# A change to a kernel

A Trainium2 kernel in raw Bass. Each change is traced through the code before it is run; then its result is given, and at the end why.

## The inputs

From the reference program:

~~~python
D_MODEL = 1024
BATCH = 1
SEQ = 1024
DEPTH = 2
GRID_W = 64
CTX_LEN = 256
N_MIXERS = 2
N_LAYERS_A = (DEPTH + 1) // 2
N_LAYERS_B = DEPTH // 2
N_MOD = 6
NA_HEADS = 16
NA_HEAD_DIM = D_MODEL // NA_HEADS
WIN_H = 8
WIN_W = 16
LRU_WIDTH = D_MODEL
LRU_BLOCKS = 4
LRU_BLOCK_W = LRU_WIDTH // LRU_BLOCKS
CONV_W = 4
LRU_C = 8.0
N_GROUPS = 4
EXPERTS_PER_GROUP = 8
N_EXPERTS = N_GROUPS * EXPERTS_PER_GROUP
TOP_K = 2
EXPERT_FF = 512
MOE_BLOCK = 128
EPS = 1e-6
kernel_name = "hybrid_na_rglru_hmoe_dit"
_drawn_inputs = setup_inputs
def setup_inputs(seed: int = 0) -> dict:
    key = jax.random.key(seed)
    ks = jax.random.split(key, 32)
    D = D_MODEL
    f32 = jnp.float32
    def nrm(k, shape, s):
        return jax.random.normal(k, shape, f32) * s
    u = jax.random.uniform(ks[17], (N_LAYERS_B, 2, LRU_WIDTH), f32, minval=0.9, maxval=0.999)
    return {
        "x": nrm(ks[0], (BATCH, SEQ, D), 1.0),
        "c": nrm(ks[1], (BATCH, D), 1.0),
        "ctx": nrm(ks[2], (BATCH, CTX_LEN, D), 1.0),
        "c_ctx": nrm(ks[3], (D,), 1.0),
        "ada_w": nrm(ks[4], (DEPTH, D, N_MOD * D), D ** -0.5),
        "ada_b": nrm(ks[5], (DEPTH, N_MOD * D), 0.02),
        "norm_g": 1.0 + nrm(ks[6], (DEPTH, 2, D), 0.02),
        "na_w_qkv": nrm(ks[7], (N_LAYERS_A, D, 3 * D), D ** -0.5),
        "na_b_qkv": nrm(ks[8], (N_LAYERS_A, 3 * D), 0.02),
        "na_rpb": nrm(ks[9], (N_LAYERS_A, NA_HEADS, 2 * WIN_H - 1, 2 * WIN_W - 1), 0.5),
        "na_w_o": nrm(ks[10], (N_LAYERS_A, D, D), D ** -0.5),
        "na_b_o": nrm(ks[11], (N_LAYERS_A, D), 0.02),
        "lru_w_in": nrm(ks[12], (N_LAYERS_B, D, 2 * LRU_WIDTH), D ** -0.5),
        "lru_b_in": nrm(ks[13], (N_LAYERS_B, 2 * LRU_WIDTH), 0.02),
        "lru_conv_w": nrm(ks[14], (N_LAYERS_B, CONV_W, LRU_WIDTH), CONV_W ** -0.5),
        "lru_conv_b": nrm(ks[15], (N_LAYERS_B, LRU_WIDTH), 0.02),
        "lru_w_gate": nrm(ks[16], (N_LAYERS_B, 2, 2, LRU_BLOCKS, LRU_BLOCK_W, LRU_BLOCK_W), LRU_BLOCK_W ** -0.5),
        "lru_b_gate": nrm(ks[18], (N_LAYERS_B, 2, 2, LRU_WIDTH), 0.02),
        "lru_lambda": jnp.log(u) - jnp.log1p(-u),
        "lru_w_o": nrm(ks[19], (N_LAYERS_B, LRU_WIDTH, D), LRU_WIDTH ** -0.5),
        "lru_b_o": nrm(ks[20], (N_LAYERS_B, D), 0.02),
        "moe_w_group": nrm(ks[21], (DEPTH, D, N_GROUPS), D ** -0.5),
        "moe_b_group": nrm(ks[22], (DEPTH, N_GROUPS), 0.01),
        "moe_w_expert": nrm(ks[23], (DEPTH, N_GROUPS, D, EXPERTS_PER_GROUP), D ** -0.5),
        "moe_b_expert": nrm(ks[24], (DEPTH, N_GROUPS, EXPERTS_PER_GROUP), 0.01),
        "moe_w1": nrm(ks[25], (DEPTH, N_EXPERTS, D, EXPERT_FF), D ** -0.5),
        "moe_w3": nrm(ks[26], (DEPTH, N_EXPERTS, D, EXPERT_FF), D ** -0.5),
        "moe_w2": nrm(ks[27], (DEPTH, N_EXPERTS, EXPERT_FF, D), EXPERT_FF ** -0.5),
        "final_g": 1.0 + nrm(ks[28], (D,), 0.02),
    }
def setup_inputs(seed=0):
    import zlib
    import numpy as np
    out = dict(_drawn_inputs(seed))
    spreads = {}
    factors = {'lru_b_gate': 6.827, 'lru_b_o': 4.926, 'moe_b_expert': 4.04, 'final_g': 2.714}
    for name, (base, spread) in spreads.items():
        noise = np.random.default_rng([zlib.crc32(name.encode()), seed]).standard_normal(out[name].shape)
        drawn = base * np.exp(spread * noise) if base else spread * noise
        out[name] = __import__('jax').numpy.asarray(drawn.astype(out[name].dtype))
    for name, factor in factors.items():
        out[name] = (out[name] * factor).astype(out[name].dtype)
    return out
~~~

## The kernel

This version passes the check below. Parts that the changes do not touch are left out, as marked.

~~~python
from contextlib import ExitStack
import numpy as np
import concourse.bass as bass
from concourse import mybir
F32 = mybir.dt.float32
F32R = mybir.dt.float32r
I32 = mybir.dt.int32
ALU = mybir.AluOpType
ACT = mybir.ActivationFunctionType
AX = mybir.AxisListType.X
P = 128
D = 1024
KD = D // P
L = 1024
C = 256
N = L + C
NTL, NTC = L // P, C // P
NT = NTL + NTC
# ... lines 19 to 21 left out
HEADS, HD = 16, 64
PAIRS = HEADS // 2
WIN_H, WIN_W = 8, 16
GROUPS, EPG = 4, 8
EXPERTS = GROUPS * EPG
FF = 512
KF = FF // P
NR = GROUPS + EXPERTS
STRIP = 32
# ... lines 31 to 36 stand in the diff
MAGIC = 12582912.0
C_IOT = EPG
C_TOK = C_IOT + ITEMS
C_PERM = C_TOK + NT
C_K31 = C_PERM + EXPERTS
C_ALL = C_K31 + EXPERTS
NMOD = 6
EPS = 1e-6
# ... lines 45 to 59 left out
def row_to_all(ap_1d, n):
    return bass.AP(tensor=ap_1d.tensor, offset=ap_1d.offset, ap=[[0, P], [1, n]])
def expand(ap, *spots):
    dims = [list(d) for d in ap.ap]
    for place, size in spots:
        dims.insert(place, [0, size])
    return bass.AP(tensor=ap.tensor, offset=ap.offset, ap=dims)
def program(nc, A, out):
    root = ExitStack()
    with root:
        def sbuf(stack, name, shape, dt=F32):
            return stack.enter_context(nc.sbuf_tensor(name, shape, dt))
# ... lines 72 to 76 left out
        def gather_sem(name):
            return root.enter_context(nc.semaphore(name))
        def semaphores_anew():
            nums = sorted(s.num for s in taken)
            first = [n for n in nums if n - 1 not in nums]
            last = [n for n in nums if n + 1 not in nums]
# ... lines 83 to 94 left out
        PS = root.enter_context(nc.psum_tensor("PS", [P, 8, 512], F32))
        banks = lambda a, n: flat(PS[:, a:a + n, :])
        ident = sbuf(root, "ident", [P, P])
        ones = sbuf(root, "ones", [P, P])
        ltri = sbuf(root, "ltri", [P, P])
        epst = sbuf(root, "epst", [P, 1])
        cst, qcol = sbuf(root, "cst", [P, C_ALL]), sbuf(root, "qcol", [P, 1])
# ... lines 102 to 109 left out
        LOCAL = 3 * P
# ... lines 111 to 132 left out
        def modulation(hT, first, room):
            slab, qT, kT, VT, V, bq, mask, sl_in, w_ps, w_used, m_out, mo = first
            with ExitStack() as st:
# ... lines 136 to 161 left out
                with nc.Block() as block:
                    @block.sync
                    def _(sp):
# ... lines 165 to 183 left out
                    def _(g):
                        g.memset(ones[:, :], 1.0).then_inc(k_id, 1)
                        g.memset(epst[:, :], EPS).then_inc(k_id, 1)
                        g.memset(ident[:, :], 0.0).then_inc(k_id, 1)
                        g.wait_ge(k_id, 3)
                        g.affine_select(out=ident[:, :], in_=ident[:, :], compare_op=ALU.not_equal, fill=1.0,
                                        base=0, pattern=[[-1, P]], channel_multiplier=1).then_inc(k_done, 1)
                        g.affine_select(out=ltri[:, :], in_=ones[:, :], compare_op=ALU.is_gt, fill=0.0,
                                        base=0, pattern=[[1, P]], channel_multiplier=-1).then_inc(k_done, 1)
                        for q in range(4):
                            g.wait_ge(k_done, q + 2)
                            g.memset(qcol[32 * q:32 * q + 32, :], float(q)).then_inc(k_done, 1)
                        g.wait_ge(k_done, 6)
                        g.iota(csi[:, 0:EPG], pattern=[[-1, EPG]], base=EPG, channel_multiplier=0).then_inc(k_io, 1)
                        g.iota(csi[:, C_IOT:C_IOT + ITEMS], pattern=[[1, ITEMS]], base=0, channel_multiplier=0).then_inc(k_io, 1)
                        g.iota(csi[:, C_TOK:C_TOK + NT], pattern=[[P, NT]], base=0, channel_multiplier=1).then_inc(k_io, 1)
                        for o in range(2):
                            g.iota(csi[:, C_PERM + o:C_PERM + EXPERTS:2], pattern=[[-1 if o else 1, EPG], [2 * EPG, 2]],
                                   base=o * (2 * EPG - 1), channel_multiplier=0).then_inc(k_io, 1)
                        g.iota(csi[:, C_K31:C_ALL], pattern=[[-1, EXPERTS]], base=EXPERTS - 1, channel_multiplier=0).then_inc(k_io, 1)
# ... lines 204 to 226 left out
                    def _(a):
# ... lines 228 to 248 left out
                        a.sem_inc(w_used, 1)
# ... lines 250 to 273 left out
                    def _(v):
# ... lines 275 to 299 left out
                        v.tensor_copy(cst[:, :], csi[:, :]).then_inc(k_cst, 1)
# ... lines 301 to 330 left out
                        for g in range(NG):
# ... lines 332 to 335 left out
                            for j in range(QT):
                                q = slice(32 * j, 32 * j + 2)
                                v.tensor_tensor(mo[g % 2][q, :], PS[q, g % 2, :], ab[q, g % 2, :], ALU.add).then_inc(m_ready, 1)
# ... lines 339 to 352 left out
                    def _(t):
# ... lines 354 to 369 left out
                        def turn(n):
# ... lines 371 to 435 left out
        def attention(hT, OT, first):
            slab, qT0, kT0, VT, V0, bq, mask, sl_in, w_ps, w_used, m_out, mo = first
            with ExitStack() as st:
# ... lines 439 to 441 left out
                tab = [[sbuf(st, f"rpb_tab{b}{j}", [P, 2 * LOCAL]) for j in range(2)] for b in range(2)]
# ... lines 443 to 449 left out
                a_passed, v_passed, sp_passed = (sem(f"at_{x}_passed") for x in ("act", "dve", "sp"))
# ... lines 451 to 455 left out
                def whole(t, j):
                    (l0, nl), (c0, nc_) = place(t, j)
                    return l0, nl + nc_
# ... lines 459 to 464 left out
                with nc.Block() as block:
                    @block.sync
                    def _(sp):
                        def load_pair(h, first=False):
                            if not first:
                                for m, last_use in ((2, ("V", 4)), (1, ("K", 4)), (0, ("Q", 4))):
                                    sp.wait_ge(w_ps, NU * (h - 1) + USE[last_use] + 1)
                                    sp.sem_inc(sp_passed, 1)
                                    sp.dma_start(slab[m][:, :, :], slab_of(bass.ds(h, 1), m)).then_inc(sl_in[m], 16)
                            for j in range(2):
                                if not first:
                                    sp.wait_ge(bt_ok, 4 * (h - 1) + 2 * j + 2)
                                    sp.sem_inc(sp_passed, 1)
                                sp.dma_start(raw[j][:, :], A["rpb_t"][bass.ds(2 * h + j, 1)].rearrange("o p n -> (o p) n")
                                             ).then_inc(rb_in[j], 16)
                        def clear_slots(h):
                            n, rows = SLOTS // PAIRS, 74
                            dst = ys_d[bass.ds(h * n, n), :].rearrange("(i p) d -> p i d", p=rows)
                            sp.dma_start(dst, expand(zero[0:rows, :], (1, n // rows))).then_inc(cl_ok, 16)
# ... lines 484 to 491 left out
                    def _(g):
                        g.memset(zero[:, :], 0.0).then_inc(zr_ok, 1)
                        def table(h, hp, j, first):
# ... lines 495 to 497 left out
                            for w in range(2):
                                g.tensor_tensor(tab[hp][j][:, w * LOCAL:(w + 1) * LOCAL], mask[:, w, :], raw[j][:, :],
                                                ALU.subtract).then_inc(bt_ok, 1)
# ... lines 501 to 512 left out
                    def _(a):
                        a.sem_inc(oe_ok, 1)
                        def evac(h, hp, i):
# ... lines 516 to 519 left out
                            a.sem_inc(a_passed, 1)
# ... lines 521 to 536 left out
                        def pair(h, hp, last):
                            for t in range(NT):
# ... lines 539 to 550 left out
                                a.sem_inc(a_passed, 1)
# ... lines 552 to 558 left out
                    def _(v):
# ... lines 560 to 564 left out
                        def least(h, hp, t, link):
                            for j in range(2):
# ... lines 567 to 576 left out
                                v.sem_inc(v_passed, 1)
# ... lines 578 to 598 left out
                    def _(pe):
                        def scores(h, hp, t):
                            q = qT[hp][:, t * P:(t + 1) * P]
                            tiles = local_tiles(t)
                            for ctx in (True, False):
                                for j in range(2):
                                    rows = slice(j * HD, (j + 1) * HD)
# ... lines 606 to 665 left out
        def projection(l, nt, Z, w_o, b_o, RL):
            n_pairs = nt // 2
            with ExitStack() as st:
# ... lines 669 to 679 left out
                nm = lambda s: sem(f"{s}_p{l}")
                wo_in = [nm(f"wo_in{h}") for h in range(2)]
                wr_in, rows_in, rows_ok, bg_ok = nm("wr_in"), nm("rows"), nm("gain"), nm("bg")
# ... lines 683 to 687 left out
                with nc.Block() as block:
                    @block.sync
                    def _(sp):
# ... lines 691 to 694 left out
                        sp.dma_start(bo[:, :], row_to_all(b_o, D)).then_inc(rows_in, 16)
# ... lines 696 to 705 left out
                        sp.dma_start(rbias[:, GROUPS:NR], row_to_all(A["moe_b_expert"][l, 0, :], EXPERTS)).then_inc(wr_in, 16)
# ... lines 707 to 714 left out
                        if nt > NTL:
                            for j in range(2):
                                sp.wait_ge(x1_ok, NTL + j - 1)
                                load_x(j, A["ctx"][0, j * P:(j + 1) * P, :])
                    @block.gpsimd
                    def _(g):
# ... lines 721 to 731 left out
                    def _(v):
                        v.wait_ge(rows_in, 128)
# ... lines 734 to 738 left out
                        def tile(n, j, w, first=False):
# ... lines 740 to 749 left out
                            v.sem_inc(sum_ok, 1)
# ... lines 751 to 759 left out
                        def logits(n):
                            v.wait_ge(rt_ok, n + 1)
                            dst = RL[:, bass.ds(n, 1), :].rearrange("p o n -> p (o n)")
                            v.tensor_tensor(dst, PS[:, 6, 0:NR], rbias[:, :], ALU.add).then_inc(rl_ok, 1)
# ... lines 764 to 776 left out
                    def _(a):
                        def tile(n, j, rows, first=False):
                            a.wait_ge(x1_ok, n + 1)
                            a.dma_start(x1_d[rows, :], x1[j][:, :]).then_inc(x_out[j], 16)
# ... lines 781 to 785 left out
                            a.dma_start(h2_d[rows, :], hb[j][:, :]).then_inc(h_out[j], 16)
# ... lines 787 to 803 left out
                    def _(t):
                        def product(n):
                            if n >= 2:
                                t.wait_ge(x1_ok, n - 1)
                            for h in range(2):
                                if n == 0:
                                    t.wait_ge(wo_in[h], 16)
                                for k in range(KD):
                                    mm = t.matmul(PS[:, 2 * (n % 2) + h, :], Z[:, k, n * P:(n + 1) * P],
                                                  wo[:, k, h * 512:(h + 1) * 512], start=(k == 0), stop=(k == KD - 1))
                            mm.then_inc(op_ok, 1)
                        def route(n):
# ... lines 816 to 818 left out
                            for k in range(KD):
                                mm = t.matmul(PS[:, 6, 0:NR], ht[n % 2][:, k, :], wr[:, k, :], start=(k == 0), stop=(k == KD - 1))
# ... lines 821 to 824 left out
                            if n + 1 < nt:
                                product(n + 1)
                            if n:
                                route(n - 1)
                            transposes(t, n, n % 2, hb, h_ok, 4, ev_ok, tr_ok)
                        route(nt - 1)
        def moe(l, nt, RL, tabs, ng):
            dst, w01 = tabs
# ... lines 833 to 840 stand in the diff
                                      (("xT", QD), ("th", P), ("u", P), ("hid", P), ("hidT", P)))
                y = [sbuf(st, f"y_{l}{h}", [P, D]) for h in range(2)]
                carved, room = [0], flat(wt[WBUF - 1][:, :, :])
                def T(*shape):
                    n = int(np.prod(shape))
                    ap = room[:, carved[0]:carved[0] + n]
                    carved[0] += n
                    assert carved[0] <= NCH * CHUNK
                    names = "abcd"[:len(shape)]
                    return ap.rearrange(f"p ({' '.join(names)}) -> p {' '.join(names)}", **dict(zip(names, shape)))
                gl, el, m4 = T(nt, GROUPS), T(nt, GROUPS, EPG), T(nt, GROUPS)
                e8, m8, oh0, oh1 = T(nt, EPG), T(nt, EPG), T(nt, EPG), T(nt, EPG)
                gmax, gsum, best, v0, v1 = (T(nt) for _ in range(5))
                goh = T(nt, GROUPS)
# ... lines 855 to 869 stand in the diff
                g_in = [gather_sem(f"rows{j}_m{l}") for j in range(DEEP)]
                ib_ok, xT_ok, th_ok, u_ok, hid_ok, hT_ok, y_ok = (nm(x) for x in ("ib", "xT", "tanh", "u", "hid", "hidT", "y"))
                passed, a_passed, sp_passed = nm("passed"), nm("act_passed"), nm("sp_passed")
                io8, iot, tok = cst[:, 0:EPG], cst[:, C_IOT:C_IOT + ITEMS], cst[:, C_TOK:C_TOK + nt]
                perm, k31 = cst[:, C_PERM:C_PERM + EXPERTS], cst[:, C_K31:C_K31 + EXPERTS]
                w13v, w2v = A["w13"][l], A["w2s"][l]
                h2v = h2_d.rearrange("n (q c) -> (n q) c", q=4)
                UP, DOWN = 3, 4
                most = dict(min_val=1, max_val=ITEMS // ROUND)
                span = dict(min_val=2, max_val=ITEMS - 6)
                with nc.Block() as block:
                    @block.sync
                    def _(sp):
                        load_gate(sp, rows_in, l, 1)
                        if l == 1:
                            sp.dma_start(ng[:, :], row_to_all(A["final_g"], D)).then_inc(rows_in, 16)
                        else:
                            load_rows(sp, rows_in, l + 1, 0, A["norm_g"][l + 1, 0, :], ng[:, :])
                        def chunk(e, b, q):
                            view = w13v[bass.ds(e, 1), q] if q < 4 else w2v[bass.ds(e, 1), q - 4]
                            sp.dma_start(wt[b][:, q, :], view.rearrange("o p c -> (o p) c")).then_inc(w_in[b][q], 16)
                        def reload(r, b):
                            e = sp.value_load(ert[0:1, bass.ds(r, 1)], min_val=0, max_val=EXPERTS - 1)
                            over = sp.value_load(bnd[0:1, bass.ds(r - 2, 1)], **span)
                            for q in range(NCH):
                                sp.wait_ge(used[q], over + (1 if q == NCH - 1 else 0))
                                sp.sem_inc(sp_passed, 1)
                                chunk(e, b, q)
                        sp.wait_ge(tab_ok, 1)
                        for b in range(WBUF):
                            e = sp.value_load(ert[0:1, b:b + 1], min_val=0, max_val=EXPERTS - 1)
                            if b == WBUF - 1:
                                sp.wait_ge(idx_ok, 1)
                            for q in range(NCH):
                                chunk(e, b, q)
# ... lines 905 to 912 stand in the diff
                        g.wait_ge(idx_ok, 1)
                        count = g.value_load(npi[0:1, 0:1], **most)
                        def gather(n, j):
                            g.tensor_copy(ib[j][:, :], idx[:, bass.ds(n, 1)]).then_inc(ib_ok, 1)
                            g.wait_ge(ib_ok, n + 1)
                            g.sem_inc(passed, 1)
                            g.indirect_dma_start(out=xg[j][:, :], out_offset=None, in_=h2v,
                                                 in_offset=bass.IndirectOffsetOnAxis(ap=ib[j][:, :], axis=0)).then_inc(g_in[j], 16)
                        for j in range(DEEP):
                            gather(j, j)
                        with g.Fori(0, count) as i:
                            for j in range(ROUND):
                                g.wait_ge(xT_ok, ROUND * i + j + 1)
                                gather(ROUND * i + DEEP + j, j % DEEP)
# ... lines 927 to 929 left out
                    def _(a):
# ... lines 931 to 934 left out
                        a.wait_ge(tab_ok, 1)
                        count = a.value_load(npi[0:1, 0:1], **most)
                        a.sem_inc(y_ok, 1)
                        for h in range(2):
                            a.sem_inc(y_out[h], 16)
                        def tanh(n):
                            a.wait_ge(used[3], n + 1)
                            a.wait_ge(hid_ok, n + 1)
                            a.activation(th[:, :], PS[:, UP, 0:P], ACT.Tanh, scale=0.5).then_inc(th_ok, 1)
                        def result(n, j, buf):
                            a.wait_ge(used[5], n + 2)
                            for g in range(4):
                                ins = a.activation(buf[STRIP * j:STRIP * (j + 1), g * QD:(g + 1) * QD],
                                                   PS[32 * g:32 * g + 32, DOWN, 0:QD], ACT.Copy)
                            ins.then_inc(y_ok, 1)
                        tanh(0)
                        with a.Fori(0, count) as i:
                            for h in range(2):
                                for j in range(DEEP):
                                    n = ROUND * i + DEEP * h + j
# ... lines 955 to 959 left out
                                a.dma_start(ys_d[bass.ds((ROUND * i + DEEP * h) * STRIP, P), :], y[h][:, :]).then_inc(y_out[h], 16)
                        for h in range(2):
                            a.wait_ge(y_out[h], 16 * count + 16)
                        a.sem_inc(a_passed, 1)
                    @block.tensor
                    def _(t):
                        t.wait_ge(a_ok, 1)
                        w = (nt + 1) * EXPERTS
                        t.matmul(PS[:, 0, 0:w], ltri[:, :], flat(A2), start=True, stop=False)
                        for k in range(nt):
                            mm = t.matmul(PS[:, 0, (k + 1) * EXPERTS:w].rearrange("p (r e) -> p r e", e=EXPERTS), ones[:, :],
                                          expand(A2[:, k, :], (1, nt - k)), start=False, stop=(k == nt - 1))
                        mm.then_inc(cn_ok, 1)
                        e32 = slice(0, EXPERTS)
                        def spread(col):
# ... lines 975 to 984 stand in the diff
                                for g in range(4):
# ... lines 986 to 991 stand in the diff
                            t.wait_ge(hid_ok, n + 1)
                            for q in range(4):
                                if turn is not None:
                                    t.wait_ge(w_in[b][q], 16 * turn + 16)
                                for c in range(2):
                                    k = 2 * q + c
                                    for g in range(4):
                                        mm = t.matmul(PS[32 * g:32 * g + 32, UP, 0:QD], xT[:, k * 32:k * 32 + 32],
                                                      wt[b][:, q, c * 1024 + g * QD:c * 1024 + g * QD + QD],
                                                      start=(k == 0), stop=(k == KD - 1))
                                mm.then_inc(used[q], 1)
                        def down(n, b, turn=None):
                            t.wait_ge(hT_ok, n + 1)
                            t.wait_ge(y_ok, n + 1)
                            for q in range(4, 6):
                                if turn is not None:
                                    t.wait_ge(w_in[b][q], 16 * turn + 16)
                                for c in range(2):
                                    k = 2 * (q - 4) + c
                                    for g in range(4):
                                        mm = t.matmul(PS[32 * g:32 * g + 32, DOWN, 0:QD], hT[:, k * 32:k * 32 + 32],
                                                      wt[b][:, q, c * 1024 + g * QD:c * 1024 + g * QD + QD],
                                                      start=(k == 0), stop=(k == KF - 1))
# ... lines 1015 to 1045 stand in the diff
                    def _(v):
                        n_ = [0]
                        def link(ins):
                            n_[0] += 1
                            ins.then_inc(dv, 1)
                            v.wait_ge(dv, n_[0])
                        def first_best(val, mx, mask, hot, width):
                            link(v.tensor_reduce(mx, val, AX, ALU.max))
                            link(v.tensor_tensor(mask, val, expand(mx, (2, width)), ALU.is_equal))
                            link(v.tensor_tensor(mask, mask, expand(io8[:, 0:width], (1, nt)), ALU.mult))
                            link(v.tensor_reduce(best, mask, AX, ALU.max))
                            link(v.tensor_tensor(hot, mask, expand(best, (2, width)), ALU.is_equal))
                        def whole(x):
                            link(v.tensor_scalar(x, x, MAGIC, None, ALU.add))
                            link(v.tensor_scalar(x, x, MAGIC, None, ALU.subtract))
                        link(v.memset(one32, 1.0))
                        link(v.memset(bndf[:, 0:1], 0.0))
# ... lines 1063 to 1065 left out
                        v.tensor_tensor(gl, gl, expand(gmax, (2, GROUPS)), ALU.subtract).then_inc(d_ok, 1)
                        rle = RL[:, 0:nt, GROUPS:NR].rearrange("p t (g e) -> p t g e", g=GROUPS)
                        link(v.tensor_tensor(el, rle, expand(goh, (3, EPG)), ALU.mult))
# ... lines 1069 to 1073 left out
                        v.tensor_tensor(v1, v1, v0, ALU.subtract).then_inc(d_ok, 1)
                        for k, oh in enumerate((oh0, oh1)):
                            link(v.tensor_tensor(OH[:, k, :, :].rearrange("p t (g e) -> p t g e", g=GROUPS),
                                                 expand(goh, (3, EPG)), expand(oh, (2, GROUPS)), ALU.mult))
                        v.tensor_tensor(A2[:, 0:nt, :], OH[:, 0, :, :], OH[:, 1, :, :], ALU.add).then_inc(a_ok, 1)
                        v.wait_ge(e_ok, 2)
                        link(v.tensor_reduce(gsum, m4, AX, ALU.add))
                        link(v.tensor_scalar(v0, v1, 1.0, None, ALU.add))
                        link(v.tensor_tensor(v0, v0, gsum, ALU.mult))
                        link(v.reciprocal(w01[:, 0, :], v0))
                        link(v.tensor_tensor(w01[:, 1, :], w01[:, 0, :], v1, ALU.mult))
                        e32 = slice(0, EXPERTS)
# ... lines 1086 to 1097 stand in the diff
                        v.wait_ge(t_ok, 1)
# ... lines 1099 to 1112 stand in the diff
                        link(v.tensor_scalar(flat(itm), flat(df), 1.0 / STRIP, -31.0 / 64, ALU.mult, ALU.add))
                        whole(flat(itm))
                        link(v.scalar_tensor_tensor(out=flat(tin), in0=flat(itm), scalar=-float(STRIP), in1=flat(df),
                                                    op0=ALU.mult, op1=ALU.add))
                        link(v.tensor_tensor(OHt, expand(flat(tin), (2, STRIP)), expand(iot[:, 0:STRIP], (1, NA)), ALU.is_equal))
                        for k in range(2):
                            link(v.tensor_tensor(OHt[:, k * nt:k * nt + nt, :], OHt[:, k * nt:k * nt + nt, :],
# ... lines 1120 to 1128 stand in the diff
                        v.sem_inc(hid_ok, 1)
                        def rows_T(n, j, turn):
                            v.wait_ge(g_in[j], 16 * turn + 16)
                            v.transpose(xT[:, :], xg[j][:, :]).then_inc(xT_ok, 1)
                        def hidden(n):
                            v.wait_ge(th_ok, n + 1)
                            v.scalar_tensor_tensor(out=u[:, :], in0=th[:, :], scalar=1.0, in1=PS[:, UP, 0:P],
                                                   op0=ALU.add, op1=ALU.mult).then_inc(u_ok, 1)
                            v.wait_ge(u_ok, n + 1)
                            v.scalar_tensor_tensor(out=hid[:, :], in0=u[:, :], scalar=0.5, in1=PS[:, UP, P:2 * P],
                                                   op0=ALU.mult, op1=ALU.mult).then_inc(hid_ok, 1)
                            v.wait_ge(used[5], n + 1)
# ... lines 1141 to 1143 left out
                        with v.Fori(0, count) as i:
                            for j in range(ROUND):
                                n = ROUND * i + j
                                v.wait_ge(used[3], n + 1)
                                rows_T(n + 1, (j + 1) % DEEP, 2 * i + (j + 1) // DEEP)
                                hidden(n)
        def combine(l, nt, tabs, ng, hT):
            dst, w01 = tabs[0], tabs[1]
            last = hT is None
            with ExitStack() as st:
                bufs = lambda name, shape, dt=F32: [sbuf(st, f"{name}_c{l}{j}", shape, dt) for j in range(2)]
                ib, wb = bufs("ib", [P, 2], I32), bufs("wb", [P, 2])
# ... lines 1156 to 1158 left out
                nm = lambda s: sem(f"{s}_c{l}")
                x_in, x_out, h_out = ([nm(f"{s}{j}") for j in range(2)] for s in ("x_in", "x_out", "h_out"))
# ... lines 1161 to 1164 left out
                with nc.Block() as block:
                    @block.sync
                    def _(sp):
                        for j in range(2):
                            sp.dma_start(xt[j][:, :], x1_d[j * P:(j + 1) * P, :]).then_inc(x_in[j], 16)
                        with sp.Fori(1, nt // 2) as i:
                            for j in range(2):
                                sp.wait_ge(x2_ok, 2 * i + j - 1)
                                sp.dma_start(xt[j][:, :], x1_d[bass.ds((2 * i + j) * P, P), :]).then_inc(x_in[j], 16)
                    @block.gpsimd
                    def _(g):
                        def gather(n, j):
                            g.wait_ge(y_used, n + 1)
                            for k in range(2):
                                g.tensor_copy(ib[j][:, k:k + 1], dst[:, k, bass.ds(n, 1)]).then_inc(ib_ok, 1)
                            g.wait_ge(ib_ok, 2 * n + 2)
                            g.sem_inc(passed, 1)
# ... lines 1182 to 1189 left out
                    def _(v):
                        v.sem_inc(y_used, 2)
# ... lines 1192 to 1243 left out
                    def _(a):
# ... lines 1245 to 1259 left out
                        def store(n, j, rows):
                            if last:
                                a.wait_ge(h_ok, n + 1)
                                a.dma_start(out[0, rows, :], hb[j][:, :]).then_inc(h_out[j], 16)
# ... lines 1264 to 1273 left out
                        rows = lambda n: bass.ds(n * P, P)
# ... lines 1275 to 1290 left out
                        for j in range(2):
                            a.wait_ge(h_out[j] if last else x_out[j], 8 * nt)
                    if not last:
                        @block.tensor
                        def _(t):
                            t.sem_inc(ev_ok, 2)
# ... lines 1297 to 1301 left out
        def recurrent(hT, zT, yb):
# ... lines 1303 to 1306 left out
            with ExitStack() as st:
# ... lines 1308 to 1321 left out
                up_ok, pad_ok, u_ok = sem("up"), sem("pads"), sem("uT")
# ... lines 1323 to 1325 left out
                sp_passed = sem("lru_sp_passed")
# ... lines 1327 to 1332 left out
                with nc.Block() as block:
                    @block.sync
                    def _(sp):
# ... lines 1336 to 1341 left out
                        def load(b, first):
                            if not first:
                                sp.wait_ge(u_ps, 2 * b)
                                sp.sem_inc(sp_passed, 1)
                            sp.dma_start(wu[:, :, :], wiv[:, :, bass.ds(LW + b * LBW, LBW)]).then_inc(wu_in, 16)
                            if first:
                                params()
                            if not first:
                                sp.wait_ge(y_ps, 2 * b)
                                sp.sem_inc(sp_passed, 1)
                            sp.dma_start(wy[:, :, :], wiv[:, :, bass.ds(b * LBW, LBW)]).then_inc(wy_in, 16)
                            if not first:
                                sp.wait_ge(i_ps, 4 * b + 1)
                                sp.sem_inc(sp_passed, 1)
# ... lines 1356 to 1362 left out
                    def _(a):
                        for s in (tr_ok, ti_ok, y2_ok):
                            a.sem_inc(s, 1)
# ... lines 1366 to 1412 left out
                    def _(v):
# ... lines 1414 to 1437 left out
                        for o in range(2):
                            once(v.memset(UP[o][:, :], 0.0))
                            v.sem_inc(pad_ok, 1)
                        v.sem_inc(c_ok, 1)
                        v.sem_inc(z_ok, 1)
                        v.sem_inc(hd_ok, 1)
                        v.sem_inc(hd_ok, 1)
                        def conv(b, o, link):
# ... lines 1446 to 1459 left out
                            v.sem_inc(pad_ok, 1)
                            v.sem_inc(u_ok, 1)
# ... lines 1462 to 1477 left out
                        def scan(b, o, d, link):
# ... lines 1479 to 1483 left out
                            turn = back if d else (lambda ap: ap)
# ... lines 1485 to 1489 left out
                            v.sem_inc(hd_ok, 1)
# ... lines 1491 to 1511 left out
                    def _(t):
# ... lines 1513 to 1529 left out
                        t.sem_inc(i_ps, 1)
# ... lines 1531 to 1550 left out
        with ExitStack() as layer:
            RL = sbuf(layer, "RL0", [P, NT, NR])
            tabs = routing_tables(layer, 0, NT)
            with ExitStack() as att:
                hT = sbuf(att, "hT", [P, KD, N])
                OT = sbuf(att, "OT", [P, KD, N])
                with ExitStack() as heads:
                    first = first_pair(heads)
# ... lines 1559 to 1589 left out
def strips(w1, w3, w2):
    up = lambda w: np.asarray(w).reshape(2, EXPERTS, 4, 8, 32, 4, P).transpose(0, 1, 3, 2, 4, 5, 6)
    both = np.stack((up(w1), up(w3)), axis=-2)
# ... lines 1593 to 1612 left out
~~~

## The check

Each version is built for the chip and then run in the instruction-level simulator with its race detector on. The run must end, and the outputs must be finite and agree with the reference within bounds. A version can fail by a data race, a semaphore race, a deadlock, NaN or inf, wrong values, a read of memory that it has not written, or a refusal by the build. The simulator fills memory that was never written with NaN and refuses most reads of bytes that still belong to an earlier tile.

## Change 1, to the kernel above

~~~diff
--- before.py
+++ after.py
@@ -31,6 +31,8 @@
 ITEMS = 148
 DEEP = 4
 ROUND = 2 * DEEP
+QUAD = 4
+MORE = 40
 SLOTS = ITEMS * STRIP
 NCH, CHUNK, WBUF = 6, 2048, 3
 QD = D // 4
@@ -833,8 +835,9 @@
             NA = 2 * nt
             with ExitStack() as st:
                 wt = [sbuf(st, f"wt{l}{b}", [P, NCH, CHUNK]) for b in range(WBUF)]
-                idx, ert, bnd, npi = (sbuf(st, f"{x}_{l}", [P, w], I32) for x, w in
-                                      (("idx", ITEMS), ("ert", EXPERTS), ("bnd", EXPERTS + 1), ("npi", 1)))
+                idx, ert, bnd, npi, eo, over_o = (sbuf(st, f"{x}_{l}", [P, w], I32) for x, w in
+                                                  (("idx", ITEMS), ("ert", EXPERTS), ("bnd", EXPERTS + 1), ("npi", 3),
+                                                   ("eo", MORE), ("over", MORE)))
                 ib = [sbuf(st, f"ib_{l}{j}", [P, 1], I32) for j in range(DEEP)]
                 xg = [sbuf(st, f"xg_{l}{j}", [P, QD]) for j in range(DEEP)]
                 xT, th, u, hid, hT = (sbuf(st, f"{x}_{l}", [P, w]) for x, w in
@@ -855,15 +858,19 @@
                 OH, prod = T(2, nt, EXPERTS), T(2, nt, EXPERTS)
                 A2, prb = T(nt + 1, EXPERTS), T(nt, EXPERTS)
                 blk, key, base, one32, j32 = (T(EXPERTS) for _ in range(5))
-                kcol, bcol, pos, rank = (T(1) for _ in range(4))
+                kcol, bcol, pos, rank, scol, mcol, ovc, lo_c, hi_c = (T(1) for _ in range(9))
+                lim, delta, H2 = T(EXPERTS), T(EXPERTS), T(MORE)
+                late = T(nt, EXPERTS)
                 gt, Z, H = T(EXPERTS), T(EXPERTS), T(EXPERTS)
-                bndf, npf = T(EXPERTS + 1), T(1)
+                bndf, npf, overf = T(EXPERTS + 1), T(3), T(MORE)
                 df, itm, tin = T(2, nt), T(2, nt), T(2, nt)
                 OHt, OHi, idf = T(NA, STRIP), T(NA, ITEMS), T(ITEMS)
                 nm = lambda s: sem(f"{s}_m{l}")
                 dv, d_ok, e_ok, a_ok, cn_ok, z_ok, t_ok, g_ok, b_ok, o_ok, i_ok = (
                     nm(x) for x in ("dve", "diff", "exp", "assigned", "counts", "order", "tables", "later", "bases", "hot", "index"))
-                rows_in, tab_ok, idx_ok = nm("rows"), nm("tab"), nm("idx")
+                rows_in, tab_ok, idx_ok, h2_ok, eo_ok, tab2_ok = nm("rows"), nm("tab"), nm("idx"), nm("hot2"), nm("experts2"), nm("tab2")
+                single = (lambda r: r % QUAD == QUAD - 1) if nt > NTL else (lambda r: r % QUAD >= QUAD - 2)
+                few = sum(single(r) for r in range(EXPERTS))
                 w_in = [[nm(f"w{b}{q}") for q in range(NCH)] for b in range(WBUF)]
                 used = [nm(f"used{q}") for q in range(NCH)]
                 y_out = [nm(f"y_out{h}") for h in range(2)]
@@ -905,8 +912,17 @@
                         with sp.Fori(1, EXPERTS // WBUF) as i:
                             for b in range(WBUF):
                                 reload(WBUF * i + b, b)
-                        for r in range(EXPERTS // WBUF * WBUF, EXPERTS):
+                        for r in range(EXPERTS // WBUF * WBUF, EXPERTS - 1):
                             reload(r, r % WBUF)
+                        sp.wait_ge(tab2_ok, 1)
+                        rest = sp.value_load(npi[0:1, 1:2], min_val=1, max_val=MORE)
+                        with sp.Fori(0, rest) as i:
+                            e = sp.value_load(eo[0:1, bass.ds(i, 1)], min_val=0, max_val=EXPERTS - 1)
+                            over = sp.value_load(over_o[0:1, bass.ds(i, 1)], min_val=2, max_val=ITEMS)
+                            for q in range(NCH):
+                                sp.wait_ge(used[q], over + (1 if q == NCH - 1 else 0))
+                                sp.sem_inc(sp_passed, 1)
+                                chunk(e, (EXPERTS - 1) % WBUF, q)
                         sp.wait_ge(rows_in, 48 if l == 1 else 112)
                     @block.gpsimd
                     def _(g):
@@ -975,10 +991,14 @@
                             return expand(col[e32, 0], (1, P))
                         t.wait_ge(z_ok, 1)
                         t.matmul(PS[:, 1, 0:32], spread(cst[:, C_TOK:C_TOK + 1]), Z[e32, :], start=True, stop=True)
-                        t.matmul(PS[:, 1, 32:64], spread(bcol), Z[e32, :], start=True, stop=True)
-                        t.matmul(PS[:, 1, 64:96], spread(rank), ident[e32, e32], start=True, stop=True).then_inc(t_ok, 1)
+                        t.matmul(PS[:, 1, 32:64], spread(mcol), Z[e32, :], start=True, stop=True)
+                        t.matmul(PS[:, 1, 64:96], spread(rank), ident[e32, e32], start=True, stop=True)
+                        t.matmul(PS[:, 1, 192:193], spread(ovc), ones[e32, 0:1], start=True, stop=True)
+                        t.matmul(PS[:, 1, 128:160], spread(mcol), ident[e32, e32], start=True, stop=True)
+                        t.matmul(PS[:, 1, 160:192], spread(ovc), ltri[e32, e32], start=True, stop=True)
+                        t.matmul(PS[e32, 1, 193:194], ltri[e32, e32], ovc[e32, :], start=True, stop=True).then_inc(t_ok, 1)
                         t.wait_ge(g_ok, 1)
-                        t.matmul(PS[:, 1, 96:128], spread(bcol), H[e32, :], start=True, stop=True).then_inc(b_ok, 1)
+                        t.matmul(PS[:, 1, 96:128], spread(mcol), H[e32, :], start=True, stop=True).then_inc(b_ok, 1)
                         for k in range(2):
                             t.wait_ge(o_ok, k + 1)
                             for a_ in range(k * nt, k * nt + nt):
@@ -986,6 +1006,9 @@
                                     mm = t.matmul(PS[32 * g:32 * g + 32, 2, 0:ITEMS], OHt[:, a_, :], OHi[:, a_, :],
                                                   start=(a_ == 0), stop=(a_ == NA - 1))
                         mm.then_inc(i_ok, 1)
+                        t.wait_ge(h2_ok, 1)
+                        t.matmul(PS[:, 1, 256:256 + MORE], spread(cst[:, C_TOK:C_TOK + 1]), H2[e32, :],
+                                 start=True, stop=True).then_inc(eo_ok, 1)
                         t.sem_inc(used[5], 1)
                         def up(n, b, turn=None):
                             t.wait_ge(xT_ok, n + 1)
@@ -1015,31 +1038,34 @@
                                 mm.then_inc(used[q], 1)
                         def bound(r):
                             return t.value_load(bnd[0:1, bass.ds(r, 1)], **span)
-                        def expert(r, b, turn, lo, hi):
-                            first = turn if b < WBUF - 1 else turn + 1
-                            with t.Fori(lo + 1, hi) as n:
-                                up(n, b)
-                                down(n - 1, b, turn)
-                            up(hi, (b + 1) % WBUF, first)
-                            down(hi - 1, b)
+                        def expert(j, turn, lo, hi, last=False):
+                            b, nb = j % WBUF, (j + 1) % WBUF
+                            first = turn + 1 if nb == 0 else turn
+                            if not single(j):
+                                with t.Fori(lo + 1, hi) as n:
+                                    up(n, b)
+                                    down(n - 1, b, turn)
+                            if not last:
+                                up(hi, nb, first)
+                            down(hi - 1, b, turn if single(j) else None)
                         t.wait_ge(tab_ok, 1)
                         up(0, 0, 0)
-                        with t.Fori(0, EXPERTS // WBUF) as i:
-                            for b in range(WBUF):
-                                lo = t.value_load(bnd[0:1, bass.ds(WBUF * i + b, 1)], min_val=0, max_val=ITEMS - 6)
-                                expert(WBUF * i + b, b, i, lo, bound(WBUF * i + b + 1))
-                        R = EXPERTS // WBUF * WBUF
-                        for r in range(R, EXPERTS):
-                            lo, hi = bound(r), bound(r + 1)
-                            if r + 1 < EXPERTS:
-                                expert(r, r - R, EXPERTS // WBUF, lo, hi)
-                            else:
-                                with t.Fori(lo + 1, hi) as n:
-                                    up(n, r - R)
-                                    down(n - 1, r - R, EXPERTS // WBUF)
-                                down(hi - 1, r - R)
-                                t.wait_ge(used[3], hi)
-                                t.wait_ge(used[5], hi + 1)
+                        TURN = WBUF * QUAD
+                        with t.Fori(0, EXPERTS // TURN) as i:
+                            for j in range(TURN):
+                                lo = t.value_load(bnd[0:1, bass.ds(TURN * i + j, 1)], min_val=0, max_val=ITEMS - 6)
+                                expert(j, QUAD * i + j // WBUF, lo, bound(TURN * i + j + 1))
+                        for r in range(EXPERTS // TURN * TURN, EXPERTS - 1):
+                            expert(r, r // WBUF, bound(r), bound(r + 1), last=(r == EXPERTS - 2))
+                        t.wait_ge(tab2_ok, 1)
+                        rest = t.value_load(npi[0:1, 1:2], min_val=1, max_val=MORE)
+                        begin = t.value_load(bnd[0:1, EXPERTS - 1:EXPERTS], **span)
+                        with t.Fori(0, rest) as i:
+                            up(begin + i, (EXPERTS - 1) % WBUF, i + (EXPERTS - 1) // WBUF)
+                            down(begin + i, (EXPERTS - 1) % WBUF, i + (EXPERTS - 1) // WBUF)
+                        total = t.value_load(npi[0:1, 2:3], min_val=2, max_val=ITEMS)
+                        t.wait_ge(used[3], total)
+                        t.wait_ge(used[5], total + 1)
                         t.sem_inc(used[3], ROUND)
                         t.sem_inc(used[5], ROUND - 1)
                     @block.vector
@@ -1086,12 +1112,19 @@
                         v.wait_ge(cn_ok, 1)
                         link(v.tensor_scalar(blk, PS[:, 0, nt * EXPERTS:(nt + 1) * EXPERTS], 1.0 / STRIP, 31.0 / 64, ALU.mult, ALU.add))
                         whole(blk)
-                        link(v.tensor_scalar(blk, blk, 2.0, None, ALU.max))
                         link(v.scalar_tensor_tensor(out=key, in0=blk, scalar=float(EXPERTS), in1=k31, op0=ALU.mult, op1=ALU.add))
                         link(v.tensor_tensor_reduce(j32[e32, :], key[e32, :], ident[e32, e32], 1.0, 0.0, ALU.mult, ALU.add, kcol[e32, :]))
                         link(v.tensor_tensor_reduce(j32[e32, :], blk[e32, :], ident[e32, e32], 1.0, 0.0, ALU.mult, ALU.add, bcol[e32, :]))
                         link(v.tensor_scalar(gt[e32, :], key[e32, :], kcol[e32, :], None, ALU.is_gt))
                         link(v.tensor_reduce(pos[e32, :], gt[e32, :], AX, ALU.add))
+                        link(v.tensor_scalar(scol[e32, :], pos[e32, :], float(EXPERTS - few), None, ALU.is_ge))
+                        link(v.tensor_scalar(mcol[e32, :], bcol[e32, :], 2.0, -1.0, ALU.max, ALU.add))
+                        link(v.tensor_scalar(ovc[e32, :], bcol[e32, :], -1.0, 0.0, ALU.add, ALU.max))
+                        link(v.scalar_tensor_tensor(out=lo_c[e32, :], in0=scol[e32, :], scalar=-1.0, in1=mcol[e32, :],
+                                                    op0=ALU.mult, op1=ALU.mult))
+                        link(v.scalar_tensor_tensor(out=mcol[e32, :], in0=mcol[e32, :], scalar=1.0, in1=lo_c[e32, :],
+                                                    op0=ALU.add, op1=ALU.add))
+                        link(v.tensor_tensor(ovc[e32, :], ovc[e32, :], scol[e32, :], ALU.mult))
                         link(v.tensor_scalar(Z[e32, :], perm[e32, :], pos[e32, :], None, ALU.is_equal))
                         link(v.tensor_tensor_reduce(j32[e32, :], Z[e32, :], iot[e32, e32], 1.0, 0.0, ALU.mult, ALU.add, rank[e32, :]))
                         v.sem_inc(z_ok, 1)
@@ -1099,14 +1132,24 @@
                         link(v.tensor_copy(ert[:, :], PS[:, 1, 0:32]))
                         link(v.tensor_tensor_scan(bndf[:, 1:EXPERTS + 1], one32, PS[:, 1, 32:64], 0.0, ALU.mult, ALU.add))
                         link(v.tensor_copy(bnd[:, :], bndf))
-                        link(v.tensor_scalar(npf, bndf[:, EXPERTS:EXPERTS + 1], 1.0 / ROUND, 0.5 - 0.5 / ROUND, ALU.mult, ALU.add))
-                        whole(npf)
+                        link(v.tensor_scalar(npf[:, 1:2], PS[:, 1, 192:193], 1.0, None, ALU.add))
+                        link(v.tensor_tensor(npf[:, 2:3], bndf[:, EXPERTS:EXPERTS + 1], PS[:, 1, 192:193], ALU.add))
+                        link(v.tensor_scalar(npf[:, 0:1], npf[:, 2:3], 1.0 / ROUND, 0.5 - 0.5 / ROUND, ALU.mult, ALU.add))
+                        whole(npf[:, 0:1])
                         v.tensor_copy(npi[:, :], npf).then_inc(tab_ok, 1)
                         v.tensor_scalar(H[e32, :], PS[e32, 1, 64:96], rank[e32, :], None, ALU.is_gt).then_inc(g_ok, 1)
                         v.wait_ge(b_ok, 1)
                         link(v.tensor_scalar(base, PS[:, 1, 96:128], float(STRIP), None, ALU.mult))
-                        link(v.tensor_tensor(prb, PS[:, 0, 0:nt * EXPERTS].rearrange("p (t e) -> p t e", e=EXPERTS),
-                                             expand(base, (1, nt)), ALU.add))
+                        link(v.tensor_scalar(lim, PS[:, 1, 128:160], float(STRIP), None, ALU.mult))
+                        link(v.scalar_tensor_tensor(out=delta, in0=PS[:, 1, 160:192], scalar=bndf[:, EXPERTS:EXPERTS + 1],
+                                                    in1=PS[:, 1, 128:160], op0=ALU.add, op1=ALU.subtract))
+                        link(v.scalar_tensor_tensor(out=delta, in0=delta, scalar=float(STRIP), in1=base,
+                                                    op0=ALU.mult, op1=ALU.subtract))
+                        before = PS[:, 0, 0:nt * EXPERTS].rearrange("p (t e) -> p t e", e=EXPERTS)
+                        link(v.tensor_tensor(late, before, expand(lim, (1, nt)), ALU.is_ge))
+                        link(v.tensor_tensor(late, late, expand(delta, (1, nt)), ALU.mult))
+                        link(v.tensor_tensor(prb, before, expand(base, (1, nt)), ALU.add))
+                        link(v.tensor_tensor(prb, prb, late, ALU.add))
                         link(v.tensor_tensor(prod, OH, expand(prb, (1, 2)), ALU.mult))
                         link(v.tensor_reduce(df, prod, AX, ALU.add))
                         link(v.tensor_copy(flat(dst[:, :, :]), flat(df)))
@@ -1120,9 +1163,20 @@
                                                  expand(tok, (2, STRIP)), ALU.mult))
                             v.tensor_tensor(OHi[:, k * nt:k * nt + nt, :], expand(itm[:, k, :], (2, ITEMS)),
                                             expand(iot, (1, nt)), ALU.is_equal).then_inc(o_ok, 1)
+                        link(v.tensor_scalar(lo_c[e32, :], PS[e32, 1, 193:194], 1.0, None, ALU.add))
+                        link(v.tensor_tensor(hi_c[e32, :], lo_c[e32, :], ovc[e32, :], ALU.add))
+                        link(v.tensor_scalar(H2[e32, :], iot[e32, 0:MORE], lo_c[e32, :], None, ALU.is_ge))
+                        v.scalar_tensor_tensor(out=H2[e32, :], in0=iot[e32, 0:MORE], scalar=hi_c[e32, :], in1=H2[e32, :],
+                                               op0=ALU.is_lt, op1=ALU.mult).then_inc(h2_ok, 1)
+                        link(v.tensor_scalar(overf, iot[:, 0:MORE], bndf[:, EXPERTS:EXPERTS + 1], -1.0, ALU.add, ALU.add))
+                        link(v.tensor_copy(overf[:, 0:1], bndf[:, EXPERTS - WBUF:EXPERTS - WBUF + 1]))
+                        link(v.tensor_copy(over_o[:, :], overf))
                         v.wait_ge(i_ok, 1)
                         link(v.tensor_scalar(idf, PS[:, 2, 0:ITEMS], 4.0, qcol[:, :], ALU.mult, ALU.add))
                         v.tensor_copy(idx[:, :], idf).then_inc(idx_ok, 1)
+                        v.wait_ge(eo_ok, 1)
+                        link(v.tensor_copy(eo[:, :], PS[:, 1, 256:256 + MORE]))
+                        v.tensor_copy(eo[:, 0:1], ert[:, EXPERTS - 1:EXPERTS]).then_inc(tab2_ok, 1)
                         v.wait_ge(idx_ok, 1)
                         v.wait_ge(tab_ok, 1)
                         count = v.value_load(npi[0:1, 0:1], **most)
~~~

### Trace

1. Hunks in diff order.
 - Constants QUAD=4 and MORE=40.
 - SBUF: npi widens to 3 columns; eo and over_o (40 columns, I32) are new.
 - Carved room (wt[2]): scol, mcol, ovc, lo_c, hi_c, lim, delta, H2, late and overf are added; npf becomes 3 wide. Semaphores h2_ok, eo_ok and tab2_ok, plus single() and few, are added.
 - sync: round 31 leaves `reload`; a Fori over `rest` loads buffer 1 from eo/over_o.
 - tensor: more matmuls into bank 1 (columns 128:194), then 256:296 from H2. The expert loop is 12 rounds long, then rounds 24..30, then a tail loop.
 - vector: single-strip tables, npf in three columns, lim/delta/late, then H2, overf, over_o and eo.

2. Do the single rounds match the single experts? The even `perm` iota gives 0,16,1,17,... and the odd one 15,31,14,30,.... So r%4==3 serves positions 31..24, and r%4==2 serves 16..23. With nt=10, few=8 and scol is pos>=24. With nt=8, few=16 and scol is pos>=16. They match. mcol is max(b,2)-1; with lo_c=-s·m it becomes m+1-s·m, giving 1 for a single and max(b,2) otherwise. ovc is max(b-1,0)·s. Non-single rounds keep at least two strips, so the Fori(lo+1, hi) body runs at least once and waits on w_in for q 4 and 5.

3. Tail tables. The column-193 matmul gives the exclusive prefix of ovc; lo_c is that plus 1, so eo[i] for i>=1 is the expert of overflow strip i-1. eo[0] is overwritten by ert[31]. rest is 1+sum(ovc), and total is bnd[32]+sum(ovc)=begin+rest. A late token gets before+32·(bnd[32]+prefix-mcol), which is strip begin+i for the first overflow at i=1. The intended arithmetic agrees.

4. Buffer turns. TURN=12, so r//3 is 4i+j//3, as passed. At j=2, nb=0 and first=turn+1. Buffer 1 serves rounds 1,4,...,28, ten loads, so tail load i is turn 10+i; `(EXPERTS - 1) // WBUF` is 10. over_o[0]=bnd[29] is the end of round 28, the previous user of buffer 1. over_o[i]=begin+i is the count after item begin+i-1. All agree.

5. Does the tail deadlock? Round 29 issues up for round 30's strip; round 30 has last=True and issues only its down. Then up(begin), down(begin), and so on. up(n) waits xT_ok n+1 and hid_ok n+1. hidden(n) waits for tanh(n), then used[5]>=n+1, which down(n-1) and the initial increment supply. down(n) waits y_ok n+1, which result(n-1) supplies after down(n-1). The order of tanh and result inside the scalar loop is left out, but neither order forms a cycle here. Final waits are total and total+1, then padding increments. It ends.

6. Bank 1 ordering. The second matmul (96:128) follows g_ok, incremented by the last vector read before the b_ok wait. The 256:296 write follows h2_ok, after the linked read of column 193. Afterward vector reads bank 2, then waits eo_ok before bank 1. Each bank-1 matmul is its own start/stop group, and start clears bits, not data. No bank conflict.

7. Operand legality. `link(v.scalar_tensor_tensor(out=delta, in0=PS[:, 1, 160:192], scalar=bndf[...], in1=PS[:, 1, 128:160], ...))` takes both tensor inputs from PSUM. The Trainium skill's PSUM page allows a VectorE instruction one such input; with two, the second reads as zeros and no error is reported. With in1 zero, delta is 32·mcol too large, which would shift late tokens by one strip. Whether the build refuses this is not shown, so this stays a second fault.

8. Room. With nt=10 the printed T() calls total about 7,350 of 12,288 floats, so the assertion holds. The order also places H2: gl through goh take about 810, OH and prod reach 2090, A2 2442, prb 2762, five 32-wide tables 2922, nine columns 2931, lim and delta 2995. H2 occupies 2995..3034, in chunk q=1 (2048..4095) of wt[2].

9. Who protects the room until its readers finish? sync loads wt[2] behind one wait: `if b == WBUF - 1: sp.wait_ge(idx_ok, 1)`, then all six chunks. idx_ok comes from `v.tensor_copy(idx[:, :], idf).then_inc(idx_ok, 1)`. Earlier tensor reads of the room (OHt, OHi) are covered, because vector first waits i_ok. Does that cover the new reader?
 PE order: `mm.then_inc(i_ok, 1)`, `t.wait_ge(h2_ok, 1)`, then the matmul with `H2[e32, :]` as moving operand, incrementing eo_ok. It comes after the i_ok producer on its queue.
 Vector order: h2_ok, overf, over_o, wait i_ok, idf, idx_ok, and only then `v.wait_ge(eo_ok, 1)`. So idx_ok does not imply eo_ok.

10. Is there another edge to sync? tab_ok is far earlier. tab2_ok, which does follow eo_ok, is awaited by sync only after all the reloads, long after wt[2] is first filled. The gather and value_load paths add none. So the DMA of chunk 1 into wt[2] columns 2048..4095 and the PE read of H2 at 2995..3034, partitions 0..31, have no ordering in either direction, in both layers. In time the small matmul may well finish first, but nothing makes it.

11. Other late readers of the room: overf is copied to over_o under a link before idx_ok; ovc, lo_c, hi_c and npf are consumed before idx_ok. eo, ert and over_o lie outside the room. Only H2 is exposed.

12. Weighing. The unordered PE read of H2 against the wt[2] load exists on every schedule, and a race detector should report it. The two-PSUM operand is earlier in program order but is documented as silent; it would appear as a build refusal or wrong values. The forecast is a data race, with the build refusal as the main alternative.

Verdict before the run: it fails with a data race (chance of passing: 5 in 100).

### Result

The version was refused by the build.

~~~text
AssertionError: scalar_tensor_tensor: in0 and in1 cannot both be in PSUM; an instruction reads at most one non-scalar input from PSUM (copy one to SBUF first)
  line 1664, in kernel: program(nc, aps, out)
  line 1618, in program: moe(0, NT, RL, tabs, ng)
  line 1071, in moe: @block.vector
  line 1144, in _: link(v.scalar_tensor_tensor(out=delta, in0=PS[:, 1, 160:192], scalar=bndf[:, EXPERTS:EXPERTS + 1],
~~~

## Trying a fix

Step 7 found the refused line: at 1144, `delta` takes PSUM columns 160:192 and 128:160 as in0 and in1. A copy of one to SBUF is needed; `delta` can hold it. Steps 9 and 10 found the hidden H2 race, so the `eo_ok` wait must precede `idx_ok`.

~~~diff
--- before.py
+++ after.py
@@ -1142,6 +1142,7 @@
                         link(v.tensor_scalar(base, PS[:, 1, 96:128], float(STRIP), None, ALU.mult))
                         link(v.tensor_scalar(lim, PS[:, 1, 128:160], float(STRIP), None, ALU.mult))
+                        link(v.tensor_copy(delta, PS[:, 1, 128:160]))
                         link(v.scalar_tensor_tensor(out=delta, in0=PS[:, 1, 160:192], scalar=bndf[:, EXPERTS:EXPERTS + 1],
-                                                    in1=PS[:, 1, 128:160], op0=ALU.add, op1=ALU.subtract))
+                                                    in1=delta, op0=ALU.add, op1=ALU.subtract))
                         link(v.scalar_tensor_tensor(out=delta, in0=delta, scalar=float(STRIP), in1=base,
                                                     op0=ALU.mult, op1=ALU.subtract))
@@ -1173,7 +1174,7 @@
                         link(v.tensor_copy(over_o[:, :], overf))
                         v.wait_ge(i_ok, 1)
+                        v.wait_ge(eo_ok, 1)
                         link(v.tensor_scalar(idf, PS[:, 2, 0:ITEMS], 4.0, qcol[:, :], ALU.mult, ALU.add))
                         v.tensor_copy(idx[:, :], idf).then_inc(idx_ok, 1)
-                        v.wait_ge(eo_ok, 1)
                         link(v.tensor_copy(eo[:, :], PS[:, 1, 256:256 + MORE]))
                         v.tensor_copy(eo[:, 0:1], ert[:, EXPERTS - 1:EXPERTS]).then_inc(tab2_ok, 1)
~~~

The linked copy leaves one PSUM tensor input, and the update of `delta` is elementwise in place. Waiting for `eo_ok` before `idx_ok` orders the H2 read before wt[2] is loaded; `h2_ok` is already given, so no cycle forms. No tile or semaphore is added. The main risk is another fault in the dynamic tail, such as a register or value bound; the printed counts agree, so a pass is likely. Chance of passing: 82 in 100.

The patched version passed the check.

The run confirms that the build now accepts the program and that the check reports no race; the patched version was not run on a chip. The patch cures the fault and adds one ordering that `idf` itself does not need: it now waits for the `H2` matmul as well. The second hunk was not tested alone. Two words overstate: "needed", since `lim` already holds the scaled operand, and "must", since sync could wait for `eo_ok` itself.

## Why change 1 failed

The Trainium skill's PSUM page limits a VectorE instruction to one tensor input from PSUM and exempts pointer scalars; here `bndf[...]` lies in SBUF anyway. Before the change, `prb` was formed from one PSUM slice of counts and `base`, which is in SBUF.

The rule for the second hunk: a load into `wt[2]` may start only after the last read of the part of the room carved from the same bytes; for example, `idx_ok` follows `eo_ok`, as in the patch, or sync waits for `eo_ok` as well before it loads `wt[2]`. Before the change, waiting for `i_ok` covered the last such read by the tensor engine.

The trace in hindsight. Step 7 found the line and quoted it, but closed on "Whether the build refuses this is not shown, so this stays a second fault", and step 12 ranked the race first. The ranking was backwards: both operands are plain slices of `PS`, allocated by `nc.psum_tensor`, so their memory is known at trace time, and a refusal, where the builder makes one, precedes any run. Wrong values were not certain either, since only an expert in a single round with more than 32 assignments has late tokens.

Steps 9 and 10, on the `H2` read against the load of `wt[2]`, were not run in the failing version. The patched version waits for `eo_ok` before it computes `idf` and increments `idx_ok`, which orders exactly that read before the load. Step 10 gives columns 2995..3034 for both layers; they hold for `nt` = 10. With `nt` = 8 the same sum puts `H2` at 2449..2488, still in chunk 1.

Step 5 says that round 30 "issues only its down". That holds for `nt` = 8, where round 30 is single; for `nt` = 10 `single(30)` is false, so its `t.Fori(lo + 1, hi)` loop first issues an `up` and a `down` for each further strip. The refusal does not depend on this.

To carry over. When a change adds a two-input VectorE instruction, check which memory each tensor input lies in; two from PSUM break the one-PSUM-input rule, and a refusal at build outranks any race forecast for the same version.
